# A change to a kernel

A Trainium2 kernel in raw Bass. Each change is traced through the code before it is run; then its result is given, and at the end why.

## The inputs

From the reference program:

~~~python
D_MODEL = 1024
BATCH = 1
SEQ = 512
DEPTH = 2
N_META = 16
BLOCK = 128
A_HEADS = 8
A_HEAD_DIM = 64
IDX_HEADS = 8
IDX_DIM = 64
TOPK_MAX = 256
N_BUCKETS = 32
MAX_DISTANCE = 128
B_HEADS = 4
B_QK_DIM = 128
B_V_DIM = 256
ROPE_BASE = 10000.0
C_HEADS = 16
C_HEAD_DIM = 64
D_FF = 2816
CONV_WIDTH = 3
EPS = 1e-6
A_Q = A_HEADS * A_HEAD_DIM
A_IQ = IDX_HEADS * IDX_DIM
B_QK = B_HEADS * B_QK_DIM
B_V = B_HEADS * B_V_DIM
EVEN_SPLITS = [A_Q, A_Q, A_Q, A_IQ, IDX_DIM, IDX_HEADS, B_QK, B_QK, B_V, B_V]
EVEN_IN = sum(EVEN_SPLITS)
EVEN_OUT = A_Q + B_V
C_W = C_HEADS * C_HEAD_DIM
ODD_IN = 3 * C_W
DEPTH_2 = 1
HEAD_DIM = 64
FOX_HEADS = 4
FOX_W = FOX_HEADS * HEAD_DIM
CONV_W = 256
CONV_K = 3
MLSTM_HEADS = 4
MLSTM_W = MLSTM_HEADS * HEAD_DIM
MLSTM_CHUNK = 64
SWA_Q_HEADS = 8
SWA_KV_HEADS = 2
SWA_W = SWA_Q_HEADS * HEAD_DIM
SWA_KV_W = SWA_KV_HEADS * HEAD_DIM
WINDOW = 128
Q_BLOCK = 128
REL_BUCKETS = 32
REL_MAX_DIST = 128
N_BRANCH = 4
IN_COLS = sum(SPLIT_SIZES)
def setup_inputs(seed=0):
    out = dict(first_inputs(seed))
    for name, value in second_inputs(seed + 1).items():
        if name != "x":
            out[name + "_2"] = value
    return out
def setup_inputs(seed=0):
    import zlib
    import numpy as np
    out = dict(_drawn_inputs(seed))
    spreads = {}
    factors = {'ffn_conv_b': 5.952,
     'fox_q_gain_2': 6.751,
     'fox_k_gain_2': 8.0,
     'mlstm_i_bias_2': 200.0,
     'mlstm_h_gain_2': 3.963,
     'swa_q_gain_2': 8.0,
     'swa_k_gain_2': 8.0,
     'swa_sinks_2': 171.665,
     'rel_bias_2': 2.968}
    for name, (base, spread) in spreads.items():
        noise = np.random.default_rng([zlib.crc32(name.encode()), seed]).standard_normal(out[name].shape)
        drawn = base * np.exp(spread * noise) if base else spread * noise
        out[name] = __import__('jax').numpy.asarray(drawn.astype(out[name].dtype))
    for name, factor in factors.items():
        out[name] = (out[name] * factor).astype(out[name].dtype)
    return out
~~~

## The kernel

This version passes the check below. Parts that the changes do not touch are left out, as marked.

~~~python
from contextlib import ExitStack, contextmanager
import numpy as np
import concourse.bass as bass
from concourse import mybir
F32 = mybir.dt.float32
F32R = mybir.dt.float32r
ALU = mybir.AluOpType
ACT = mybir.ActivationFunctionType
AX_X = mybir.AxisListType.X
P = 128
D = 1024
KB = D // P
META = 16
SEQ = 512
T1 = META + SEQ
# ... lines 16 to 45 left out
        self.sem, self.made, self.read = sem, Count(), {}
    def by(self, ins, k=1):
        ins.then_inc(self.sem, k)
        self.made.step(k)
# ... lines 50 to 53 left out
    def last(self, eng):
        eng.wait_ge(self.sem, self.made.value())
# ... lines 56 to 89 left out
PLAN = make_plan()
UNITS = PLAN["total"]
LOADS = UNITS // LOADS_UNITS
PARAMS = {}
def lay_params():
    at = 0
    for name, cols in (("g_mix0", 8), ("g_ffn0", 8), ("g_mix1", 8), ("g_ffn1", 8), ("g_final", 8), ("g_attn", 8),
                       ("g_ffn2", 8), ("gn", 8), ("conv0", 4 * FB), ("conv1", 4 * FB), ("conv2", 6), ("fq", 1),
                       ("fk", 1), ("sq", 1), ("sk", 1), ("mh", 2), ("rowbias", 1),
                       ("g_both", 8)):
# ... lines 100 to 108 left out
    for name, cols in (("flip", 128), ("cap", 128), ("blockones", 128), ("stickstart", 544), ("rot", 128),
                       ("cos", 528), ("sin", 528), ("decay", 4 * 528), ("selneg", 512), ("onehot1", 384),
                       ("onehot2", 384), ("sele1", 256), ("sele2", 256), ("selu", 4)):
# ... lines 112 to 118 left out
TRI = 1360
def program(nc, xT, w_all, params, consts, extra, sinks, relb1, relb2, scratch, out):
    ctx = ExitStack()
    with ctx:
# ... lines 123 to 128 left out
        ps = ctx.enter_context(nc.psum_tensor("ps", [P, 8, 512], F32))
# ... lines 130 to 148 left out
        raw = sb("raw", [P, 2, KB, 256])
        wh, wl = sb("wh", [P, 4, KB, P], F32R), sb("wl", [P, 4, KB, P], F32R)
# ... lines 151 to 157 stand in the diff
        def param(name, c=0, rows=P):
            a = PARAMS[name][0] + c
            return par[0:rows, a:a + 1]
# ... lines 161 to 164 left out
        class Cut:
            def __init__(self, at=0, arena=arena):
                self.at, self.arena = at, arena
                self.end = 2 * YW if arena is Yf else ARENA
            def __call__(self, words, rows=P, **dims):
                v = self.arena[0:rows, self.at:self.at + words]
# ... lines 171 to 188 left out
        sq_made, sq_used, rms_sum, rms_std = (signal(n) for n in ("sq_made", "sq_used", "rms_sum", "rms_std"))
# ... lines 190 to 193 left out
        sig = {n: signal(n) for n in (
# ... lines 195 to 197 left out
            "idx_dup_read", "p_scores", "p_lo", "p_logits", "p_exp", "p_scaled", "p_turned", "p_copied", "p_av",
            "p_hi", "row_log", "row_scan", "bc_made", "bc_copied", "m_w", "m_wd", "m_s", "m_a", "m_o", "m_ss",
# ... lines 200 to 206 stand in the diff
        block = ctx.enter_context(nc.Block())
        @contextmanager
# ... lines 209 to 219 left out
        def unit(stage, b, i=0):
            u = stage.first + b
            return u % 4, i * stage.advance + (u // 4 + 1)
        def acc(j, T):
            return ps[:, 2 * j:2 * j + 2, 0:T // 2] if T != T2 else ps[:, 2 * j, :]
        def cols(ap, T):
            return ap.rearrange("p (h n) -> p h n", h=2) if T != T2 else ap
# ... lines 227 to 230 left out
        def pe_first(pe, units, T, before=None, both=False):
            js, ns = unit(*units[3])
            xh, xl = normed(T)
            for group in [(k, units[:3]) for k in range(KB)] + [(k, units[3:]) for k in range(KB)]:
                k = group[0]
                if len(group[1]) == 3:
                    h_ready.take(pe, "pe")
                for stage, b in group[1]:
                    j, n = unit(stage, b)
                    if k == 0:
                        pe.wait_ge(split_ready[j], n)
                        if len(group[1]) == 1:
                            rms_std.take(pe, "pe")
                        elif stage.first + b >= 4:
                            pe.wait_ge(acc_free[j], n - 1)
                    for part, (w, x) in enumerate(((wh, xh), (wh, xl), (wl, xh))):
                        for h, (c0, c1) in enumerate(spans(T, b)):
                            mm = pe.matmul(ps[:, 2 * j + h, 0:c1 - c0], w[:, j, k, :], moving(x, k, c0, c1),
# ... lines 249 to 254 stand in the diff
                        pe.wait_ge(cst_landed, 16)
                    else:
                        pe.wait_ge(acc_free[js], ns - 1)
                    norm_pe(pe, T, js, both)
        def three_products(pe, bank, j, k, x, blk, first, last, T=T1):
# ... lines 260 to 264 left out
        def woven_group(pe, u, k, bank, before, x=None, last=KB - 1, T=T1):
            j, n = u % 4, u // 4 + 1
            if k == 0:
                pe.wait_ge(split_ready[j], n)
                pe.wait_ge(acc_free[before % 4], before // 4 + 1)
# ... lines 270 to 272 left out
        def woven_evac(v, u, bank, dst, scale=1.0):
            v.wait_ge(unit_done[u % 4], u // 4 + 1)
            o, src, r = cols(dst, T1), ps[:, bank:bank + 2, 0:264], cols(rs_view(T1), T1)
            if scale == 1.0:
                ins = v.tensor_tensor(o, src, r, ALU.mult)
            else:
                ins = v.scalar_tensor_tensor(out=o, in0=src, scalar=scale, in1=r, op0=ALU.mult, op1=ALU.mult)
# ... lines 280 to 284 left out
        def pe_units(pe, stage, T, src=None, blocks=tuple(range(KB)), groups=None, only=None, start=0, ready=None):
# ... lines 286 to 310 left out
        def evac_units(v, stage, T, dst, scale=1.0, only=None):
# ... lines 312 to 322 left out
        def evac_trip(v, stage, i, dst, n):
            for b in range(n):
                j, k = unit(stage, b, i)
                v.wait_ge(unit_done[j], k)
                v.tensor_tensor(dst[:, b], acc(j, T2), rs_view(T2), ALU.mult).then_inc(acc_free[j], 1)
        def split_hi(act, j, landed):
            act.wait_ge(raw_landed[j // 2], landed)
            act.activation(wh[:, j], raw[:, j // 2, :, P * (j % 2):P * (j % 2) + P], ACT.Copy).then_inc(hi_split, 1)
        def split_after(act, stage, units, i=0):
# ... lines 332 to 338 left out
        def evac_act(act, stage, T, dst, func, only=None):
# ... lines 340 to 348 left out
        def residual_unit(v, stage, T, off, i, b):
# ... lines 350 to 353 left out
            v.tensor_tensor(x, acc(j, T), x, ALU.add).then_inc(acc_free[j], 1)
        YBLK = {T: (lambda part, T=T: part[:, 0:(KB if T == T1 else 10) * T].rearrange("p (b t) -> p b t", t=T))
                for T in (T1, T2)}
        def norm_views(T, both=False):
            cut = Cut()
            sq, total = cut(4 * T, a=4), cut(T)
            return (sq, total) + ((cut(4 * T, a=4), cut(T)) if both else ())
        def first_rs():
            return Yf[:, KB * T1:KB * T1 + T2]
        def rsqrt(act, done, dst, src, bias, scale):
            acts.by(act.activation(dst, src, ACT.Ln, bias=bias, scale=scale))
            acts.last(act)
            done.by(act.activation(dst, dst, ACT.Exp, scale=-0.5))
        def norm_pe(pe, T, j, both):
            views = norm_views(T, both)
# ... lines 369 to 371 left out
            if both:
                mm = pe.matmul(ps[:, 2 * j + 1, :], ones, views[3], start=True, stop=True)
# ... lines 374 to 385 stand in the diff
                    j, n = unit(stage, b % 4, b // 4)
                    act.wait_ge(acc_free[j], n)
                x = X[:, b, off:off + T]
                n_hi.by(act.activation(normed(T)[0][:, b], norm_cols(x, T), ACT.Copy, scale=param(gain, b)))
                if stage is not None:
                    split_hi(act, j, (n + 1) * 16)
                if b >= 4:
                    sq_used.take(act, "act")
                ins = act.activation(views[0][:, b % 4], x, ACT.Square)
                if both:
                    ins = act.activation(views[2][:, b % 4], x, ACT.Square, scale=param("g_final", b))
                sq_made.by(ins)
            sq_used.take(act, "act", 4)
# ... lines 399 to 407 stand in the diff
            else:
                rsqrt(act, rms_std, cols(rs, T), acc(j, T), eps[:, 0:1], 1.0 / D)
            if then is not None:
                act.preload_act_table(then)
        def norm_dve(v, stage, T, off, gain, first, both=False):
            views = norm_views(T, both)
            xh, xl = normed(T)
            for b in range(KB + 1):
                if b < KB and stage is not None:
                    residual_unit(v, stage, T, off, b // 4, b % 4)
                if b:
# ... lines 419 to 424 left out
                    for sq, total in ((views[0], views[1]), (views[2], views[3]))[:1 + both] if both else (views,):
# ... lines 426 to 429 left out
                        if both and total is views[1]:
# ... lines 431 to 434 left out
            rs = rs_view(T)
            if both:
                sig["rs_first"].take(v, "dve")
                dve.by(v.tensor_tensor(rs, ps[:, 2 * j + 1, :], first_rs(), ALU.mult))
                dve.last(v)
                sig["rs_mean"].by(v.tensor_tensor(rs, rs, first_rs(), ALU.mult))
# ... lines 441 to 449 stand in the diff
            return cut(2 * (T + 2), a=2), cut(2 * TU, a=2), cut(2 * TU, a=2), cut(2 * TU, a=2)
        def ffn_act(act, l):
# ... lines 452 to 454 left out
            for c, (m0, n) in enumerate(CHUNKS):
                st = PLAN[f"ffn{l}_up{c}"]
                counts = [(sig["prod_hi"].made, 2), (sig["g_silu"].made, 2)]
                if conv:
                    counts.append((sig["g_conv"].reader("act"), 2))
                with loop(act, n // 2, counts) as i:
# ... lines 461 to 468 left out
                    for mm in range(2):
                        j, k = unit(st, 2 + mm, i)
                        act.wait_ge(acc_free[j], k)
                        sig["prod_hi"].by(act.activation(
                            YBLK[TU](Yh)[:, bass.ds(i * 2 + mm, 1), :].rearrange("p a n -> p (a n)"), t[:, mm],
                            ACT.Copy))
# ... lines 475 to 479 left out
        def ffn_dve(v, l, off):
# ... lines 481 to 484 left out
            rs = rs_view(T)
# ... lines 486 to 534 left out
        def ffn_pe(pe, l):
            T, TU = FFN_T[l]
            pe_first(pe, [(PLAN[f"ffn{l}_up0"], b) for b in range(4)], T)
            for c, (m0, n) in enumerate(CHUNKS):
                pe_units(pe, PLAN[f"ffn{l}_up{c}"], T, start=(c == 0))
                before = y_ready.reader("pe").value()
# ... lines 541 to 573 left out
        def turn_copy(eng, who, jobs, scale=1.0, between=None, base=6, first=0, centred=None):
# ... lines 575 to 611 left out
        def tables_store(act, tb):
            sig["v_made"].take(act, "act")
            act.activation(tb["vec"][0], ps[0:8, 6, 0:384], ACT.Copy)
            sig["v_copied"].by(act.activation(tb["vec"][1], ps[0:8, 7, 0:384], ACT.Copy))
            sig["v_copied"].last(act)
            for which in range(2):
                act.dma_start(scratch[which], tb["vec"][which]).then_inc(v_written, 16)
# ... lines 619 to 623 left out
        def tables_copy(act, dst):
            sig["tb_made"].take(act, "act")
            sig["tb_copied"].by(act.activation(dst, ps[:, 0:4, :].rearrange("p a b -> p (a b)"), ACT.Copy))
# ... lines 627 to 633 left out
        def tables_product(pe, tb):
            pe.wait_ge(b_landed, 80)
            sig["memset_done"].take(pe, "pe")
            for which in range(2):
                mm = pe.matmul(ps[0:8, 6 + which, 0:384], tb["rel"][which], tb["onehot"][which], start=True, stop=True)
            sig["v_made"].by(mm)
# ... lines 640 to 642 left out
                mm = pe.matmul(ps[:, a, :], flip, hank[:, 512 * a:512 * a + 512], start=True, stop=True)
            sig["tb_made"].by(mm)
# ... lines 645 to 657 stand in the diff
                if fill:
                    fill(n, 0)
                if n < N:
                    c = cases[n]
                    if n:
                        pe.wait_ge(sig["p_logits"].sem, done + n)
# ... lines 664 to 667 left out
                    fill(n, 1)
                if 0 <= n - 2 < N:
# ... lines 670 to 680 stand in the diff
                    m, c = n - 1, cases[n - 1]
                    R = c["R"]
                    pe.wait_ge(sig["p_scaled"].sem, done + m + 1)
                    for hh in range(2):
                        for c0, nk, turned, copied, vals in c["tiles"]:
                            mm = flip_over(pe, turned[hh], p["L"][0:R, m % 2, hh, c0:c0 + nk])
                    sig["p_turned"].by(mm)
        def pairs_act(act, cases, p, done=0, fill=None):
            N = len(cases)
            for n in range(N + 2):
                if fill:
                    fill(n, 0)
                if n < N:
                    c, a = cases[n], n % 2
                    R, K = c["R"], c["K"]
                    act.wait_ge(sig["p_logits"].sem, done + n + 1)
                    for hh in range(2):
                        lg = p["L"][0:R, a, hh, 0:K]
                        ins = act.activation(lg, lg, ACT.Exp, bias=p["nm"][0:R, a, hh:hh + 1],
                                             accum_out=p["sm"][0:R, a, hh:hh + 1])
                    if c["sink"] is not None:
                        ins = act.activation(p["es"][:, a], p["es"][:, a], ACT.Exp)
                    sig["p_exp"].by(ins)
                if fill:
                    fill(n, 1)
# ... lines 706 to 712 stand in the diff
                    for dst, src in c["copies"]:
                        ins = act.activation(dst, src, ACT.Copy)
                    sig["p_copied"].by(ins)
        def pairs_dve(v, cases, p, done=0, fill=None, between=None):
            N = len(cases)
            for n in range(N + 2):
                if fill:
                    fill(n, 0)
                if n < N:
                    c, a = cases[n], n % 2
                    R, K = c["R"], c["K"]
                    v.wait_ge(sig["p_scores"].sem, done + n + 1)
                    if n >= 2:
                        v.wait_ge(sig["p_turned"].sem, done + n - 1)
                    for hh in range(2):
                        ins = v.tensor_tensor_reduce(
                            out=p["L"][0:R, a, hh, 0:K], in0=c["src"][hh], in1=c["add"][hh], scale=1.0,
# ... lines 730 to 732 left out
                    if c["sink"] is None:
# ... lines 734 to 742 left out
                if n < N:
                    if between:
                        between(n)
                    v.wait_ge(sig["p_exp"].sem, done + n + 1)
                    if c["sink"] is not None:
                        dve.by(v.tensor_tensor(p["sm"][:, a], p["sm"][:, a], p["es"][:, a], ALU.add))
                        dve.last(v)
                    dve.by(v.reciprocal(p["rc"][0:R, a], p["sm"][0:R, a]))
                    dve.last(v)
                    for hh in range(2):
                        probs = p["L"][0:R, a, hh, 0:K]
                        ins = v.tensor_scalar(probs, probs, p["rc"][0:R, a, hh:hh + 1], None, ALU.mult)
                    sig["p_scaled"].by(ins)
# ... lines 756 to 762 stand in the diff
            iq, ikk = cut(4 * T1, b=4), cut(T1)
            w = Cut()
            rq, rk = w(2 * T1, b=2), w(2 * T1, b=2)
            at = cut.at
            rvT = cut(4 * T1, b=4)
            hank = Cut(at)(2048)
            at = cut.at
            V = cut(5 * 512, t=5)
            w = Cut(at)
            flip = w(128)
            onehot, vec = [w(384, rows=33) for _ in range(2)], [w(384, rows=8) for _ in range(2)]
            relu = Cut(at)(4 * 512, a=2, h=2)
# ... lines 775 to 781 stand in the diff
            split = Cut(cut.at, arena_r)
# ... lines 783 to 789 stand in the diff
                masks.append(A[:, a:a + P * i + META])
            heads = lambda t: t.rearrange("p (h c) -> p h c", h=8)
            return dict(q=YBLK[T1](Yf[:, 0:YW])[:, 4:8], k=YBLK[T1](Yf[:, YW:2 * YW])[:, 4:8], iq=iq, ikk=ikk, rq=rq,
                        rk=rk, rvT=rvT, V=V, relu=relu, masks=masks, p=p, vT=vT, iwT=iwT, cap=cap, TBh=heads(TBh),
                        TBl=heads(TBl), TBhl=(TBh, TBl), ident_r=ident_r, iwt=iwt, m8=m8, PTm=PTm,
                        tables=dict(rel=rel, onehot=onehot, vec=vec, hank=hank, flip=flip))
        def head(a, h, c0, c1):
            return a[64 * (h % 2):64 * (h % 2) + 64, h // 2, c0:c1]
        QTILE = [(0, META)] + [(META + P * i, META + P * i + P) for i in range(4)]
        def dsa_cases(d):
            cases = []
            for i, (q0, q1) in enumerate(QTILE):
                R, K = q1 - q0, P * i + META
                for b in range(4):
                    scores, src, tiles = [], [], []
                    for part in range(4):
                        for hh in range(2):
                            h = 2 * b + hh
                            bank = S_BANK + hh if i < 4 or hh == 0 else F_BANK
                            sc = both(bank) if i == 4 else ps[:, bank, :]
                            ql = head(d["q"], h, q0, q1)
                            one = d["ident_r"][0:R, 0:R]
                            if part == 0:
                                src.append(sc[0:R, 0:K])
                            if part == 0 and i:
                                scores.append((sc[0:R, 0:P * i], ql, head(d["k"], h, META, META + P * i), True))
                            if part == 1:
                                scores.append((sc[0:R, P * i:K], ql, head(d["k"], h, 0, META), i in (0, 4)))
                            for TB in (d["TBh"], d["TBl"]):
                                if part == 2 and i:
                                    w = min(2, i) * P
                                    scores.append((sc[0:R, P * i - w:P * i], one, TB[:, h, 2 * P - w:2 * P], False))
                                if part == 3 and i < 2:
                                    a = (P, P - META)[i]
                                    scores.append((sc[0:R, P * i:K], one, TB[0:R, h, a:a + META], False))
                    for s in range(i):
# ... lines 826 to 836 stand in the diff
                    cases.append(dict(R=R, K=K, scores=scores, src=src, add=[add, add], tiles=tiles, copies=copies,
                                      yh=YBLK[T1](Yh)[:, b, q0:q1], yl=YBLK[T1](Yl)[:, b, q0:q1], sink=None))
# ... lines 839 to 842 left out
        def dsa_v_jobs(d):
            return [([(d["vT"][:, b, q0:q1], P * b) for b in range(4)], [(q1 - q0, (0, 512), d["V"][0:q1 - q0, i])])
# ... lines 845 to 852 left out
        def dsa_pe(pe):
            d = dsa_views()
            pe_first(pe, [(PLAN["a_iq"], b) for b in range(4)], T1, before=sig["v_copied"])
# ... lines 856 to 926 left out
        def dsa_dve(v):
# ... lines 928 to 933 left out
            v.tensor_tensor(cols(d["iwT"], T1), w[64:72], r[64:72], ALU.mult).then_inc(acc_free[j], 1)
            ROUNDS = (KEEP - META) // 8
            def top_k(i, r0, r1):
# ... lines 937 to 946 left out
                if r1 == ROUNDS:
                    dve.by(v.tensor_scalar(rest, rest, TAKEN_LIMIT, NEG, ALU.is_gt, ALU.mult))
                    dve.by(v.memset(d["masks"][i][:, P * i:P * i + META], 0.0))
# ... lines 950 to 954 left out
            for tick in range(TICKS):
# ... lines 956 to 958 left out
                if tick == 10:
                    turn_copy(v, "dve", dsa_turns(d), base=0)
                    sig["idx_dup"].take(v, "dve")
                    sig["idx_dup_read"].by(v.tensor_copy(cols(d["ikk"][64:128], T1), ps[64:128, 2:4, 0:264]))
                    turned_all(v, "dve")
                if tick in INDEX:
# ... lines 965 to 970 stand in the diff
                        if b == 0 and hh == 0:
                            ins = v.tensor_scalar(A, r, w, None, ALU.mult)
# ... lines 973 to 978 left out
                    elif m >= 8:
# ... lines 980 to 1001 left out
        def ret_views():
            cut = Cut()
            q, k = cut(2 * T1, b=2), cut(2 * T1, b=2)
            vT1 = Cut(0)(4 * T1, b=4)
            AT = cut(2 * TRI, b=2)
            vT0 = Cut(5 * T1)(4 * T1, b=4)
            V, G = cut(5 * 512, t=5), cut(4 * T1, b=4)
# ... lines 1009 to 1026 left out
        def ret_fill_pe(pe, u, k, ks):
            before = PLAN["b_g0"].first + 2 if u == PLAN["b_q1"].first else u - 1
# ... lines 1029 to 1096 left out
        def ret_first_pe(pe):
# ... lines 1098 to 1100 left out
            for n in range(4):
                if n == 1:
                    pe.wait_ge(sig["p_lo"].sem, 20)
# ... lines 1104 to 1295 left out
        PAIRS = 8
        STEPS = 3 * PAIRS
# ... lines 1298 to 1308 left out
        CQK = PLAN["c_qk"]
        UB = 2 * unit(CQK, 0)[0]
        Z_BANK = [(UB + 2) % 8, (UB + 4) % 8]
        A_BANK = (UB + 6) % 8
        assert unit(PLAN["c_out"], 0)[0] * 2 == UB
        def stick_views():
            cut = Cut()
            V = cut(5 * 1024, t=5)
# ... lines 1317 to 1322 left out
            AT, AX = cut(2 * 512, h=2), cut(384)
# ... lines 1324 to 1353 left out
        def stick_z(pe, n):
            b, x = n // 3, n % 3
            q, k = stick_qk(b)
            bank = Z_BANK[n % 2]
            if x == 0:
                before, filled = unit(CQK, 2 * b + 1)
                pe.wait_ge(acc_free[before], filled)
# ... lines 1361 to 1366 left out
        def stick_turn(pe, d, m):
            x, bank = m % 3, Z_BANK[m % 2]
            w, a = STEP_WIDTH[x], d["keep"][x]
            pe.wait_ge(sig["a_made"].sem, m + 1)
            if x == 2:
                pe.wait_ge(sig["lead_lo"].sem, m // 3 + 1)
            for at, *cols_ in STEP_EXTRA[x]:
                for hh in range(2):
                    pe.transpose(ps[:, A_BANK, cols_[hh]:cols_[hh] + P], a[:, hh * w + at:hh * w + at + P], ident)
            for slot, at in enumerate(STEP_SLOTS[x]):
                for hh in range(2):
                    mm = pe.transpose(ps[:, bank + hh, P * slot:P * slot + P], a[:, hh * w + at:hh * w + at + P], ident)
            sig["a_turned"].by(mm)
# ... lines 1380 to 1385 stand in the diff
                c0, c1 = (0, LEAD) if t < 0 else (LEAD + P * t, LEAD + P * t + P)
                for i, (s, slot) in enumerate(tiles):
                    for hh in range(2):
                        if slot == "e0":
                            a = d["AX"][:, P * hh:P * hh + P]
                        elif slot == "e1":
                            a = d["AX"][:, 256 + 124 * hh:256 + 124 * hh + LEAD]
                        else:
                            a = d["AT"][:, hh, P * slot:P * slot + P]
                        mm = pe.matmul(o_sums(slice(64 * hh, 64 * hh + 64), c0, c1),
                                       d["V"][:, s, P * b + 64 * hh:P * b + 64 * hh + 64], a,
                                       start=(i == 0), stop=(i == len(tiles) - 1), skip_group_check=True)
            sig["o_used"].by(mm)
        STICK_FILL = [(2, 2), (2, 4), (4, 2)]
        def stick_pe(pe):
# ... lines 1401 to 1407 left out
            turn_pe(pe, v_jobs(d["vT"], d["V"], T1, 8), lambda n: after[n] and stick_group(pe, *after[n]))
# ... lines 1409 to 1440 left out
        def stick_act(act):
# ... lines 1442 to 1446 left out
            turn_copy(act, "act", v_jobs(d["vT"], d["V"], T1, 8),
                      between=lambda n: n == 5 and split_after(act, CQK, (0,)))
            split_after(act, CQK, (1,))
            for n in range(STEPS + 2):
                b, x = n // 3, n % 3
                if n < STEPS:
                    w, bank = STEP_COLS[x], Z_BANK[n % 2]
                    act.wait_ge(sig["z_made"].sem, n + 1)
                    if n >= 2:
                        act.wait_ge(sig["a_turned"].sem, n - 1)
                    for out, sign, at in ((d["keep"], 1.0, 0), (d["rest"], -1.0, 1)):
                        ins = act.activation(by_head(out[x], x, at)[:, :, 0:w], ps[:, bank:bank + 2, 0:w], ACT.Sigmoid,
                                             scale=sign)
                        if x == 1:
                            ins = act.activation(by_head(out[2], 2, at)[:, :, 512:528], ps[:, bank:bank + 2, 400:416],
                                                 ACT.Sigmoid, scale=sign)
                    sig["s_made"].by(ins)
                if 0 <= n - 1 < STEPS:
                    m, bank = n - 1, Z_BANK[(n - 1) % 2]
                    act.wait_ge(sig["a_turned"].sem, m + 1)
# ... lines 1467 to 1475 stand in the diff
                    split_after(act, CQK, (2 * b + 1,))
                if x == 1 and n >= 4:
                    act.wait_ge(sig["o_used"].sem, n - 1)
                    sig["oT_hi"].by(act.activation(rest_cols(Yh, b - 1), o_sums(slice(0, P), LEAD, T3), ACT.Copy))
                if x == 2 and n < STEPS:
                    act.wait_ge(sig["o_used"].sem, n - 1)
                    sig["lead_hi"].by(act.activation(lead_cols(Yh, b), o_sums(slice(0, P), 0, LEAD), ACT.Copy))
# ... lines 1483 to 1488 stand in the diff
            v.memset(d["V"][:, 4], 0.0)
            evac_units(v, PLAN["c_v"], T1, d["vT"][:, :, ::-1], only=range(4, 8))
            turn_copy(v, "dve", v_jobs(d["vT"], d["V"], T1, 8), between=lambda n: n == 4 and stick_evac(v, 0))
# ... lines 1492 to 1498 left out
            for n in range(STEPS + 2):
                b, x = n // 3, n % 3
                if x and b + 1 < PAIRS:
                    stick_evac(v, 2 * (b + 1) + x - 1)
                if n < STEPS:
# ... lines 1504 to 1509 stand in the diff
                if x == 1 and n >= 4:
                    v.wait_ge(sig["oT_hi"].sem, b)
                    sig["oT_lo"].by(v.tensor_tensor(rest_cols(Yl, b - 1), o_sums(slice(0, P), LEAD, T3),
                                                    rest_cols(Yh, b - 1).bitcast(F32), ALU.subtract))
                if x == 2 and n < STEPS:
# ... lines 1515 to 1520 stand in the diff
        WOVEN = PLAN["woven"].first
        WOVEN_GROUPS = [(WOVEN + u, k) for u in range(PLAN["woven"].units) for k in range(KB)]
        def fill_bank(u):
            return F_BANK + (u - WOVEN) % 2
        def fill_pe(pe, u, k):
            before = u - 2 if u >= WOVEN + 2 else max(x for x in range(WOVEN) if x % 4 == F_BANK // 2)
            woven_group(pe, u, k, fill_bank(u), before, T=T2)
# ... lines 1528 to 1530 left out
        def fill_dve(v, u, k):
            if k == KB - 1:
                dst, scale = fill_outs()[u - WOVEN]
                v.wait_ge(unit_done[u % 4], u // 4 + 1)
                src = ps[:, fill_bank(u), :]
                if scale == 1.0:
                    ins = v.tensor_tensor(dst, src, rs_view(T2), ALU.mult)
                else:
                    ins = v.scalar_tensor_tensor(out=dst, in0=src, scalar=scale, in1=rs_view(T2), op0=ALU.mult,
# ... lines 1540 to 1548 left out
        def b2_views():
# ... lines 1550 to 1561 left out
            return dict(
                consts, rows=at(0, T2, rows=68), M=at(512, T2, rows=4), u=at(1024, T2, rows=4),
# ... lines 1564 to 1574 left out
                G=blocks(13312, 13824, 0, 512, 1024, 15360, 14336, 14848),
# ... lines 1576 to 1604 left out
        def fox_cases(d):
            cases = []
            for t in range(4):
                for b in range(2):
# ... lines 1609 to 1615 left out
                    tiles = [(P * s, P, [ps[:, T_BANK + hh, P * s:P * s + P] for hh in range(2)],
# ... lines 1617 to 1619 left out
                    cases.append(dict(
                        R=P, K=K, scores=scores, src=[ps[:, hh, 0:K] for hh in range(2)],
                        add=[d["NC"][:, 2 * b + hh, 0:K] for hh in range(2)], tiles=tiles,
                        copies=[(d["f_PT"][:, :, 0:K], ps[:, T_BANK:T_BANK + 2, 0:K])],
                        yh=YBLK[T2](Yh)[:, b, q0:q0 + P], yl=YBLK[T2](Yl)[:, b, q0:q0 + P], sink=None))
# ... lines 1625 to 1656 left out
        def fox_act(act, fill):
# ... lines 1658 to 1672 left out
            bias = par[64:68, PARAMS["rowbias"][0]:PARAMS["rowbias"][0] + 1]
# ... lines 1674 to 1740 left out
                    sig["mo_den"].by(v.tensor_scalar(d["mo"], d["mo"], CAP, 1.0, ALU.min, ALU.add))
            pairs_dve(v, fox_cases(d), fox_pairs(d), DSA_STEPS, fox_fill(fill), between)
        MP = [(b, s) for b in range(2) for s in range(4)]
        def mlstm_turns(d):
            rows = [(d["u"][:, P * t:P * t + P], 4 * t) for t in range(4)]
# ... lines 1746 to 1769 left out
        def mlstm_pe(pe, fill):
            d = b2_views()
            pe.wait_ge(sig["p_lo"].sem, DSA_STEPS + FOX_STEPS)
# ... lines 1773 to 1797 left out
        def mlstm_w(act, d, n):
# ... lines 1799 to 1802 left out
            for hh in range(2):
                h = 2 * b + hh
                ins = act.activation(d["W"][:, n % 2, hh, 0:T2 - P * s], d["NC"][:, h, P * s:T2], ACT.Exp,
                                     bias=d["ue"][:, 4 * s + h:4 * s + h + 1])
            sig["m_w"].by(ins)
        def mlstm_square(act, d, b):
            act.wait_ge(sig["m_den"].sem, b + 1)
# ... lines 1810 to 1865 left out
        def mlstm_h(v, d, b):
# ... lines 1867 to 1872 left out
            sig["m_den"].by(v.tensor_tensor(d["dn"], den, d["dn"], ALU.max))
            v.wait_ge(sig["m_rd"].sem, b + 1)
            sig["m_h"].by(v.tensor_tensor(d["h"], ps[:, O_AT, :], d["dn"], ALU.mult))
        def mlstm_y(v, d, b):
            v.wait_ge(sig["mo_done"].sem, 1)
# ... lines 1878 to 1908 left out
        def swa_cases(d):
            cases = []
            sink = d["sink"].rearrange("p (a b) -> p b a", a=2)
            for b in range(4):
                for t in range(4):
# ... lines 1914 to 1919 left out
                    tiles = [(P * a, P, [ps[:, T_BANK + hh, P * a:P * a + P] for hh in range(2)],
# ... lines 1921 to 1923 left out
                    cases.append(dict(
                        R=P, K=K, scores=scores, src=[ps[:, hh, 0:K] for hh in range(2)],
                        add=[d["TB"][:, b + 4 * hh, 256 - K:256] for hh in range(2)], tiles=tiles,
                        copies=[(d["s_PT"][:, :, 0:K], ps[:, T_BANK:T_BANK + 2, 0:K])], sink=sink[:, b],
                        yh=YBLK[T2](Yh)[:, 6 + b, q0:q0 + P], yl=YBLK[T2](Yl)[:, 6 + b, q0:q0 + P]))
# ... lines 1929 to 2008 left out
        def merge_pe(pe):
            d = b2_views()
            pe.wait_ge(sig["p_lo"].sem, DSA_STEPS + FOX_STEPS + SWA_STEPS)
# ... lines 2012 to 2014 left out
            before = y_ready.reader("pe").value()
# ... lines 2016 to 2021 left out
            for b, ks in ready + [(b, range(8)) for b in range(4, 8)]:
                for k in ks:
                    if b == 0:
                        pe.wait_ge(y_ready.sem, before + k + 1)
# ... lines 2026 to 2045 left out
        def merge_dve(v):
            d = b2_views()
            t, MG = d["t"], d["MG"]
            for i in range(4):
                if i:
                    st = PLAN[f"gates{i}"]
                    for b in range(8):
                        j, n = unit(st, b)
                        v.wait_ge(unit_done[j], n)
                        v.tensor_tensor(d["G"][b], acc(j, T2), rs_view(T2), ALU.mult).then_inc(acc_free[j], 1)
# ... lines 2056 to 2082 left out
        def _(sp):
# ... lines 2084 to 2103 left out
            sp.dma_start(blocks[:, 0:4], X[:, 0:4, META:META + T2]).then_inc(out_stored, 16)
            for b in range(4):
                j, n = unit(last, b, 1)
                sp.wait_ge(acc_free[j], n)
                sp.dma_start(blocks[:, 4 + b], X[:, 4 + b, META:META + T2]).then_inc(out_stored, 16)
            sp.wait_ge(out_stored, 5 * 16)
        @block.gpsimd
        def _(pool):
            pool.memset(eps[:, 0:1], EPS).then_inc(pool_zero, 1)
            pool.memset(eps[:, 1:2], 64 * EPS).then_inc(pool_zero, 1)
# ... lines 2114 to 2118 left out
            split_lo(0)
            with pool.Fori(1, UNITS // 4) as i:
# ... lines 2121 to 2127 stand in the diff
                ret_pe(pe, g, Fill(lambda u, k, ks: ret_fill_pe(pe, u, k, ks), ret_groups(g)))
            b_out_pe(pe)
# ... lines 2130 to 2137 left out
            ffn_pe(pe, 2)
        @block.scalar
# ... lines 2140 to 2151 stand in the diff
                ret_act(act, g, Fill(lambda u, k, ks: ret_fill_act(act, u, k, ks), ret_groups(g)))
            norm_act(act, PLAN["b_out"], T1, 0, "g_ffn0", (PLAN["ffn0_up0"], 3), ACT.Silu)
            ffn_act(act, 0)
            norm_act(act, PLAN["ffn0_down2"], T1, 0, "g_mix1", (PLAN["c_v"], 3))
            stick_act(act)
            norm_act(act, PLAN["c_out"], T3, META - LEAD, "g_ffn1", (PLAN["ffn1_up0"], 3), ACT.Silu)
            ffn_act(act, 1)
            sig["gain_both"].take(act, "act")
            norm_act(act, PLAN["ffn1_down2"], T2, META, "g_both", (PLAN["f_q"], 1), both=True)
# ... lines 2161 to 2166 left out
            norm_act(act, PLAN["merge_out"], T2, META, "g_ffn2", (PLAN["ffn2_up0"], 3), ACT.Silu)
            ffn_act(act, 2)
        @block.vector
        def _(v):
            tables_dve(v, dsa_views()["tables"])
# ... lines 2172 to 2174 left out
            norm_dve(v, None, T1, 0, "g_mix0", (PLAN["a_iq"], 3))
# ... lines 2176 to 2291 left out
def lay_small(a):
# ... lines 2293 to 2308 left out
    rows = np.zeros((68, 1), np.float32)
# ... lines 2310 to 2332 left out
~~~

## The check

Each version is built for the chip and then run in the instruction-level simulator with its race detector on. The run must end, and the outputs must be finite and agree with the reference within bounds. A version can fail by a data race, a semaphore race, a deadlock, NaN or inf, wrong values, a read of memory that it has not written, or a refusal by the build. The simulator fills memory that was never written with NaN and refuses most reads of bytes that still belong to an earlier tile. The race detector takes semaphore waits and drains, with what follows from them, as order. Queue order serves between TensorE's matmuls and transposes, except in the row-tile case below; on another engine it does not order a compute instruction's write after an earlier compute instruction's read, whatever the distance. It also counts as data races, when nothing orders them, two engines on one PSUM bank and 32-partition quadrant, reads included; two matmuls from different row tiles of one tiling mode into one bank and quadrant; and two Pool instructions in which different Q7 cores both read or both write the same 16 partitions, the cores being counted from each operand's start partition. A wait on an engine's compute instruction covers its earlier compute instructions. Most reads of SBUF or PSUM bytes last written under another tensor's name are refused, padding included.

## Change 1, to the kernel above

~~~diff
--- before.py
+++ after.py
@@ -151,7 +151,7 @@
         par = sb("par", [P, NPARAM])
         cst = sb("cst", [P, NCONST])
         eps = sb("eps", [P, 2])
-        ARENA = 16700
+        ARENA = 17040
         with nc.sbuf_tensor("arena_r", [P, ARENA], F32R) as arena_r:
             pass
         arena = sb("arena", [P, ARENA])
@@ -200,7 +200,8 @@
             "m_std", "mg_sum", "mg_hi", "memset_done", "stage_dve", "o_used", "row_done", "gain_both", "rs_first",
             "rs_mean", "rs_second", "gate_act", "row_bias", "out_gate", "u_made", "u_read", "mo_exp", "m_sq",
             "e_read", "m_h", "m_hi", "m_y", "m_lo", "ret_t", "ret_sum", "ret_sq", "ret_hi", "ret_y", "ret_lo",
-            "mo_den", "mo_done", "m_den", "m_rd", "a_made", "lead_lo", "a_turned", "a_copied", "s_made", "lead_hi")}
+            "mo_den", "mo_done", "m_den", "m_rd", "a_made", "lead_lo", "a_turned", "a_copied", "s_made", "lead_hi",
+            "a_second")}
         turn_done = [signal(f"turn_done{q}") for q in range(2)]
         turn_out = [signal(f"turn_out{q}") for q in range(2)]
         turn_count = {}
@@ -249,6 +250,8 @@
                                            start=(k == 0 and part == 0), stop=(k == KB - 1 and part == 2))
                     if k == KB - 1:
                         mm.then_inc(unit_done[j], 1)
+                if k == 1 and len(group[1]) == 3 and before is not None:
+                    tables_product(pe, dsa_views()["tables"])
                 if k == NORM_AT and len(group[1]) == 3:
                     if before is not None:
                         before.take(pe, "pe")
@@ -374,12 +377,12 @@
             rms_sum.by(mm)
         def norm_act(act, stage, T, off, gain, first, then=None, both=False):
             views = norm_views(T, both)
-            if stage is not None:
-                act.preload_act_table_set("natural_log_exp_and_others")
+            act.preload_act_table_set("natural_log_exp_and_others")
             for b in range(KB):
                 if stage is None and b == 2:
                     for j in (2, 3):
                         split_hi(act, j, 16)
+                    tables_store(act, dsa_views()["tables"])
                 if stage is None:
                     act.wait_ge(x_landed[b // 2], 16)
                 else:
@@ -399,9 +402,7 @@
             j, _ = unit(*first)
             rms_sum.take(act, "act")
             rs = rs_view(T)
-            if stage is None:
-                rms_std.by(act.activation(cols(rs, T), acc(j, T), ACT.Sqrt, bias=eps[:, 0:1], scale=1.0 / D))
-            elif both:
+            if both:
                 rsqrt(act, sig["rs_first"], first_rs(), acc(j, T), eps[:, 0:1], 1.0 / D)
                 sig["rs_mean"].take(act, "act")
                 rsqrt(act, sig["rs_second"], rs, rs, eps[:, 0:1], 1.0 / D)
@@ -441,9 +442,6 @@
                 sig["rs_second"].take(v, "dve")
                 rms_std.by(v.tensor_tensor(rs, rs, first_rs(), ALU.mult))
             rms_std.take(v, "dve")
-            if stage is None:
-                dve.by(v.reciprocal(rs, rs))
-                dve.last(v)
         FFN_T = [(T1, T1), (T3, T2), (T2, T2)]
         def ffn_views(T, TU):
             cut = Cut()
@@ -645,13 +643,15 @@
         S_BANK, F_BANK, T_BANK, O_AT, M_AT_BANK = 0, 4, 2, 6, 7
         def both(bank):
             return ps[:, bank:bank + 2, :].rearrange("p a b -> p (a b)")
-        def pairs_views(cut, tail):
-            L, PT = cut(4 * T1, a=2, h=2), cut(2 * 640, h=2)
+        def pairs_views(cut, tail, width=T1):
+            L, PT = cut(4 * width, a=2, h=2), cut(2 * 640, h=2)
             D, small = tail(4 * P, a=2, h=2), tail(20)
             return dict(L=L, PT=PT, D=D, **pairs_small(small))
         def pairs_small(small):
             views = (small[:, 4 * a:4 * a + 4].rearrange("p (a h) -> p a h", a=2) for a in range(5))
             return dict(zip(("mx", "nm", "sm", "rc", "es"), views))
+        def sums_bank(done, m):
+            return O_AT + m % 2 if done else O_AT
         def pairs_pe(pe, cases, p, done=0, fill=None):
             N = len(cases)
             for n in range(N + 2):
@@ -670,11 +670,12 @@
                     m, c = n - 2, cases[n - 2]
                     R = c["R"]
                     pe.wait_ge(sig["p_copied"].sem, done + m + 1)
-                    if m:
-                        pe.wait_ge(sig["p_lo"].sem, done + m)
+                    banks = 2 if done else 1
+                    if m >= banks:
+                        pe.wait_ge(sig["p_lo"].sem, done + m + 1 - banks)
                     for a, (c0, nk, turned, copied, vals) in enumerate(c["tiles"]):
                         for hh in range(2):
-                            mm = pe.matmul(ps[64 * hh:64 * hh + 64, O_AT, 0:R], vals[hh], copied[hh], start=(a == 0),
+                            mm = pe.matmul(ps[64 * hh:64 * hh + 64, sums_bank(done, m), 0:R], vals[hh], copied[hh], start=(a == 0),
                                            stop=(a == len(c["tiles"]) - 1), skip_group_check=True)
                     sig["p_av"].by(mm)
                 if 0 <= n - 1 < N:
@@ -706,7 +707,7 @@
                 if 0 <= n - 2 < N:
                     m, c = n - 2, cases[n - 2]
                     act.wait_ge(sig["p_av"].sem, done + m + 1)
-                    sig["p_hi"].by(act.activation(c["yh"], ps[:, O_AT, 0:c["R"]], ACT.Copy))
+                    sig["p_hi"].by(act.activation(c["yh"], ps[:, sums_bank(done, m), 0:c["R"]], ACT.Copy))
                 if 0 <= n - 1 < N:
                     m, c = n - 1, cases[n - 1]
                     act.wait_ge(sig["p_turned"].sem, done + m + 1)
@@ -756,7 +757,7 @@
                 if 0 <= n - 2 < N:
                     m, c = n - 2, cases[n - 2]
                     v.wait_ge(sig["p_hi"].sem, done + m + 1)
-                    sig["p_lo"].by(v.tensor_tensor(c["yl"], ps[:, O_AT, 0:c["R"]], c["yh"].bitcast(F32),
+                    sig["p_lo"].by(v.tensor_tensor(c["yl"], ps[:, sums_bank(done, m), 0:c["R"]], c["yh"].bitcast(F32),
                                                    ALU.subtract))
         def dsa_views():
             cut = Cut()
@@ -775,7 +776,7 @@
             A = cut(1344)
             at = cut.at
             tail = Cut(YW + KB * T1, Yf)
-            p = pairs_views(cut, tail)
+            p = pairs_views(cut, tail, 640)
             w = Cut(at)
             vT, iwT = w(4 * T1, b=4), w(T1)[64:72]
             cap = tail(P)
@@ -783,7 +784,7 @@
             TBh, TBl, ident_r = split(2048), split(2048), split(P)
             cut = Cut(split.at)
             iwt, m8, rel = cut(32, t=4), cut(8), [cut(8, rows=33) for _ in range(2)]
-            PTm = cut(2 * P, rows=16, h=2)
+            PTm = cut(2 * P, h=2)
             masks = [None]
             for i in range(1, 5):
                 a = sum(P * x + META for x in range(1, i))
@@ -826,11 +827,12 @@
                         tiles.append((P * s, P, [ps[:, T_BANK + hh, P * s:P * s + R] for hh in range(2)],
                                       [d["p"]["PT"][:, hh, P * s:P * s + R] for hh in range(2)],
                                       [d["V"][:, s + 1, P * b + 64 * hh:P * b + 64 * hh + 64] for hh in range(2)]))
-                    meta = [ps[0:META, M_AT_BANK, P * hh:P * hh + R] for hh in range(2)]
-                    tiles.append((P * i, META, meta, [d["PTm"][:, hh, 0:R] for hh in range(2)],
-                                  [d["V"][0:META, 0, P * b + 64 * hh:P * b + 64 * hh + 64] for hh in range(2)]))
-                    turned = ps[0:META, M_AT_BANK, 0:2 * P].rearrange("p (h c) -> p h c", h=2)
-                    copies = [(d["PTm"][:, :, 0:R], turned[:, :, 0:R])]
+                    rows = P if i else META
+                    meta = [ps[0:rows, M_AT_BANK, P * hh:P * hh + R] for hh in range(2)]
+                    tiles.append((P * i, rows, meta, [d["PTm"][0:rows, hh, 0:R] for hh in range(2)],
+                                  [d["V"][0:rows, 0, P * b + 64 * hh:P * b + 64 * hh + 64] for hh in range(2)]))
+                    turned = ps[0:rows, M_AT_BANK, 0:2 * P].rearrange("p (h c) -> p h c", h=2)
+                    copies = [(d["PTm"][0:rows, :, 0:R], turned[:, :, 0:R])]
                     if i:
                         copies.insert(0, (d["p"]["PT"][:, :, 0:P * i], ps[:, T_BANK:T_BANK + 2, 0:P * i]))
                     add = causal[0:META, 384:384 + META] if i == 0 else d["masks"][i]
@@ -965,6 +967,8 @@
                     m = INDEX[tick]
                     i, b = m // 4 + 1, m % 4
                     A = d["masks"][i][:, 0:P * i]
+                    if m == 15:
+                        v.memset(d["V"][:, 0], 0.0)
                     v.wait_ge(sig["idx_relu"].sem, m + 1)
                     for hh in range(2):
                         r, w = d["relu"][:, m % 2, hh, 0:P * i], d["iwt"][:, i - 1, 2 * b + hh:2 * b + hh + 1]
@@ -1380,6 +1384,7 @@
         def stick_av(pe, d, m):
             b, x = m // 3, m % 3
             pe.wait_ge(sig["a_copied"].sem, m + 1)
+            pe.wait_ge(sig["a_second"].sem, m + 1)
             if x == 0 and b:
                 pe.wait_ge(sig["oT_lo"].sem, b)
             for t, tiles in STEP_AV[x]:
@@ -1467,9 +1472,10 @@
                     if m:
                         act.wait_ge(sig["o_used"].sem, m)
                     e = EXTRA_COLS[m % 3]
+                    ins = act.activation(d["AT"][:, 0], ps[:, bank, :], ACT.Copy)
                     if e:
-                        act.activation(d["AX"][:, 0:e], ps[:, A_BANK, 0:e], ACT.Copy)
-                    sig["a_copied"].by(act.activation(d["AT"], ps[:, bank:bank + 2, :], ACT.Copy))
+                        ins = act.activation(d["AX"][:, 0:e], ps[:, A_BANK, 0:e], ACT.Copy)
+                    sig["a_copied"].by(ins)
                 if x == 1 and b + 1 < PAIRS:
                     split_after(act, CQK, (2 * b + 2,))
                 if x == 0 and 1 <= b < PAIRS:
@@ -1483,6 +1489,11 @@
         def stick_evac(v, u):
             q_k = stick_qk(u // 2)[u % 2]
             woven_evac(v, CQK.first + u, UB, q_k[:, ::-1] if u % 2 else q_k, 1.0 if u % 2 else 64 ** -0.5)
+        def stick_second(v, d, m):
+            v.wait_ge(sig["a_turned"].sem, m + 1)
+            if m:
+                v.wait_ge(sig["o_used"].sem, m)
+            sig["a_second"].by(v.tensor_copy(d["AT"][:, 1], ps[:, Z_BANK[m % 2] + 1, :]))
         def stick_dve(v):
             d = stick_views()
             evac_units(v, PLAN["c_v"], T1, d["vT"][:, :, ::-1], only=range(4))
@@ -1504,6 +1515,8 @@
                     w, keep, rest = STEP_WIDTH[x], d["keep"][x], d["rest"][x]
                     v.wait_ge(sig["s_made"].sem, n + 1)
                     for hh in range(2):
+                        if hh and n:
+                            stick_second(v, d, n - 1)
                         for at, k, first in STEP_SCANS[x]:
                             r = rest[:, hh * w + at:hh * w + at + k]
                             dve.by(v.tensor_tensor_scan(r, r, d["start"][:, first:first + k], 0.0, ALU.mult, ALU.add))
@@ -1515,6 +1528,8 @@
                     v.wait_ge(sig["lead_hi"].sem, b + 1)
                     sig["lead_lo"].by(v.tensor_tensor(lead_cols(Yl, b), o_sums(slice(0, P), 0, LEAD),
                                                       lead_cols(Yh, b).bitcast(F32), ALU.subtract))
+                if n == STEPS:
+                    stick_second(v, d, n - 1)
                 if n < STEPS:
                     dve.last(v)
                     sig["a_made"].by(v.tensor_tensor(keep[:, 0:2 * w], keep[:, 0:2 * w], rest[:, 0:2 * w], ALU.mult))
@@ -2121,7 +2136,6 @@
                 split_lo(i)
         @block.tensor
         def _(pe):
-            tables_product(pe, dsa_views()["tables"])
             dsa_pe(pe)
             ret_first_pe(pe)
             for g in range(2):
@@ -2140,12 +2154,12 @@
         def _(act):
             tables_load(act, dsa_views()["tables"])
             act.wait_ge(pool_zero, 2)
+            act.preload_act_table_set("natural_log_exp_and_others")
             for j in range(2):
                 split_hi(act, j, 16)
-            tables_store(act, dsa_views()["tables"])
             act.wait_ge(par_landed, 16)
+            norm_act(act, None, T1, 0, "g_mix0", (PLAN["a_iq"], 3))
             tables_reload(act, 0, dsa_views()["tables"]["hank"])
-            norm_act(act, None, T1, 0, "g_mix0", (PLAN["a_iq"], 3))
             dsa_act(act)
             ret_first_act(act)
             for g in range(2):
~~~

### Trace

1. The hunks in order:
- `ARENA` goes from 16700 to 17040 words.
- Signal `a_second` is added.
- `pe_first` calls `tables_product` (banks 6, 7) after k = 1 of the first group.
- `norm_act` always preloads the log/exp set and, in the first norm, calls `tables_store` at b == 2. The first norm uses `rsqrt`, and the DVE reciprocal goes.
- `pairs_views` gets `width`; `sums_bank` alternates banks 6 and 7 when `done` is nonzero, with the `p_lo` wait one case looser.
- DSA's `L` gets rows of 640 words, and `PTm` gets 128 rows.
- The meta tile of `dsa_cases` has 128 rows for i > 0.
- DVE clears `V[:, 0]` at m == 15.
- `AT[:, 1]` of the stick part is now copied by DVE (`stick_second`), and `stick_av` waits for it.
- The start of the PE and ACT queues is reordered.

2. Arena layout for `dsa_views`, in words. `iq` is 0..2112 and `ikk` ends at 2640. `rvT` ends at 4752, `V` at 7312 and `A` at 8656. `L` takes 4 x 640 = 2560 and ends at 11216. `PT` takes 1280 and ends at 12496. `TBh` ends at 14544, `TBl` at 16592, `ident_r` at 16720, `iwt` at 16752, `m8` at 16760, the two `rel` at 16776 and `PTm` at 17032. The limit of 17040 holds, with 8 words spare. Growth is 340 words per partition, 1360 bytes. The whole SBUF total cannot be formed.

3. Can the moved `tables_product` deadlock? At ACT's b == 2, `split_hi` for j = 2, 3 is issued before `tables_store`, so unit 2's split does not depend on the store. The PE groups k = 0 and 1 need blocks 0 and 1, whose ACT activations are also earlier. The product then signals `v_made`, the store runs and signals `v_copied`, and PE takes `before` at `NORM_AT` before `norm_pe` touches unit 3's banks. Units 0 to 2 use banks 0 to 5 and the product uses 6 and 7. No cycle shows, and no bank is shared.

4. Is the first `rs` still right? `rsqrt` computes Ln(scale*x + eps) and then Exp(-0.5 * that), with `acts.last` between. That is 1/sqrt, so the removed reciprocal is not needed. DVE still takes `rms_std`. Closed.

5. Does the memset of `V[:, 0]` hit live data? `relu` starts at the same word as `V`, so `V[:, 0]` is `relu[:, 0, 0]`. It is last read by m = 14, hh = 0. The hh = 1 instruction of m = 14 updates the same `A`, which needs a wait on the hh = 0 one, but those lines are left out. m = 15 uses relu slot 1, words 1024 onward of `V`, so the memset does not touch its input. A writer of the V tiles must wait for m = 15's reads of that slot in any case. The exact wait is in left-out lines. No fault is shown here.

6. The widened meta tile. For i > 0 `rows = P`, so the tile is `(P * i, 128, ...)`. `pairs_pe` then executes `flip_over(pe, turned[hh], p["L"][0:R, m % 2, hh, c0:c0 + nk])`, reading columns 128i to 128i + 128. For i = 4 this is 512..640, inside the new width, so bounds hold.

7. Who writes those columns? `pairs_dve` writes `out=p["L"][0:R, a, hh, 0:K]` with `K = P * i + META`. ACT's Exp and DVE's scaling also cover 0:K only. For i = 1, K = 144, so columns 144..256 are read by PE but not produced by the pair. The question is whether something earlier left finite values there. The zero rows of `V` would remove finite values, but zero times NaN is NaN.

8. Earlier writers of the range under the name `arena`. `vT` starts at 8656, the start of `L`, and has 4 x 528 = 2112 words, ending at 10768. `iwT` has 528 words from 10768, but `[64:72]` restricts it to eight partitions. The slots of `L` are (0,0) 8656..9296, (0,1) 9296..9936, (1,0) 9936..10576 and (1,1) 10576..11216. The first three lie wholly in `vT`, so their excess columns hold old finite values.

9. Slot (1,1) lies partly outside. Case n = 4 is i = 1, b = 0, with a = 0. Its reads stay in the first two slots. Case n = 5 is i = 1, b = 1, with a = 1. For hh = 1 the flip reads columns 128..256, words 10704..10832. Columns 144 and up are not written by the pair. `vT` covers them to 10768. Words 10768..10832 are left, on all partitions except 64..71.

10. Could another earlier use have filled them? The norm views end at 2640. `rq` and `rk` end at 2112, `rvT` at 4752, and `hank` at 4688. The `flip`, `onehot`, `vec` and `relu` views start at 4752 and end by 6800. The masks `A` end at 8656. `PT` begins only at 11216, and the split tables at 12496. In the i = 0 cases slot (1,1) gets columns 0..16 on 16 rows only. The DSA part is the first use of the arena after the first norm. No view of this phase reaches 10768..10832 on the other partitions. The added memset covers `V[:, 0]` only, and no hunk clears `L`.

11. Middle and last trips. For i = 3 the unwritten part of slot (1,1) is columns 400..512, words 10976..11088. For i = 4 it is columns 528..640, words 11104..11216. Each tile size reaches fresh words. The old code read only 16 columns of the meta tile, all within K, so it never touched them.

12. Consequence: the flip reads never-written words, which the simulator fills with NaN. The turned rows go to `PTm[0:128]`, and the matmul multiplies NaN by the zero rows of `V[:, 0]`, so the sums are NaN too.

13. Remaining places. `sums_bank` has PE at case m wait for `p_lo` of case m - 2, which read the same bank; this fits two banks. DSA keeps one bank, so its meta tile in bank 7 is clear. For stick, ACT reads `Z_BANK` while DVE reads `Z_BANK + 1`, which are different banks, and `stick_av` waits for both signals. Whether `stick_z` for step n is ordered after DVE's new read of step n - 2 depends on left-out lines of `stick_z` and `stick_pe`. That is open, and it comes later in the kernel.

14. Weighing: the certain fault is the read of unwritten words of `L` slot (1,1) at DSA case 5, on every schedule. The possible `stick_z` race is later and unproved. The forecast is a read of never-written memory, with NaN following it into the sums.

Verdict before the run: it reads memory that it has not written, or goes out of bounds (chance of passing: 9 in 100).

### Result

The version produced NaN or inf.

~~~text
NonfiniteError: ps has 7680 nan elements, 23.4375%
~~~

## Trying a fix

Steps 7 to 12 found it: case 5 flips words 10704 to 10832 of `L` slot (1,1). Words 10768 to 10832 are unwritten outside partitions 64 to 71, so 64 * 120 = 7680 NaN, and 7680 of 128 * 256 in `turned` is 23.4375%. Separately, step 13's open read needs an order.

~~~diff
--- before.py
+++ after.py
@@ -1360,4 +1360,6 @@
             q, k = stick_qk(b)
             bank = Z_BANK[n % 2]
+            if n >= 2:
+                pe.wait_ge(sig["a_second"].sem, n - 1)
             if x == 0:
                 before, filled = unit(CQK, 2 * b + 1)
@@ -2183,4 +2185,5 @@
         @block.vector
         def _(v):
+            v.memset(dsa_views()["p"]["L"][:, 1, 1, 192:640], 0.0)
             tables_dve(v, dsa_views()["tables"])
             v.wait_ge(par_landed, 16)
~~~

The memset fills words 10768 to 11216, every unwritten word the wider flips reach, before any other use; `vT` leaves finite values in the rest. The later `iwT` write is likely ordered through the first norm and `unit_done`. The added wait orders `stick_z` after the DVE read two steps back; a deadlock there would need left-out PE groups to come later than `STICK_FILL` suggests. Left-out users of bank 7 remain the main risk. Chance of passing: 77 in 100.

The patched version passed the check.

The run confirms that filling those words of `L`, together with the added wait in `stick_z`, is enough for the checker; the patched version was not run on a chip. The memset cures the fault and keeps the whole change. "step 13's open read needs an order" was a guess at left-out lines, and no run showed such a race. The `a_second` wait in `stick_z` was never tested alone, and the printed lines do not tell whether it is needed.

## Why change 1 failed

The rule comes from the statement of the check: memory that was never written holds NaN. Zero rows of `V[:, 0]` cancel only finite values, so every excess column of `L` needs one.

Before the change the meta tile was META columns wide and stayed inside `0:K`.

On a chip those words hold whatever was left there. Finite leftovers would cancel, and NaN or inf would not, so harm there is unclear.

The trace in hindsight. The cause was right, and the read of unwritten words in step 14 did take place. The kind of failure that step 14 and the verdict forecast was wrong, since the check reported NaN values in `ps` and did not refuse the read of `L`. Steps 8 to 10 decided the case and hold. Step 12's NaN in the sums was not shown, as the message fits the turned tile. Steps 5 and 13 rested on left-out lines. The patched version keeps the memset of `V[:, 0]` and the stick copies, so its pass clears step 5's doubt for the checker. It also adds a wait in `stick_z`, so its pass alone does not tell whether step 13's read was already ordered.

To carry over. When a tile is widened past its written columns and zero rows in the other operand are meant to cancel the excess, check for every buffer slot and partition that the excess holds a finite value written earlier under that tensor's name.
